# A change to a kernel

A Trainium2 kernel in raw Bass. Each change is traced through the code before it is run; then its result is given, and at the end why.

## The inputs

From the reference program:

~~~python
D_MODEL = 1024
BATCH = 1
SEQ = 512
DEPTH = 2
GRID_W = 64
CTX_LEN = 256
HEAD_DIM = 64
NA_HEADS = 4
NA_ROWS = 8
NA_COLS = 16
MLA_HEADS = 4
MLA_Q_LORA = 256
MLA_KV_LORA = 192
MLA_NOPE = 64
MLA_ROPE = 32
MLA_V = 64
SG_GROUPS = 4
SG_CHUNK = 128
SG_WIDTH = 256
GQA_HEADS = 4
GQA_KV_HEADS = 2
N_BRANCH = 4
BRANCH_WIDTH = 256
FFN_DIM = 2816
CONV_WIDTH = 3
Q_BLOCK = 128
ROPE_THETA = 10000.0
EPS = 1e-6
NEG_INF = -1e30
NA_IN = 3 * NA_HEADS * HEAD_DIM
MLA_IN = MLA_Q_LORA + MLA_KV_LORA + MLA_ROPE
SG_IN = 2 * SG_WIDTH
GQA_IN = (GQA_HEADS + 2 * GQA_KV_HEADS) * HEAD_DIM
IN_WIDTH = NA_IN + MLA_IN + SG_IN + GQA_IN
kernel_name = "hybrid_natten_mla_gmlp_gqa_diffusion_block"
~~~

The reference program's inputs, by name, type and shape:

~~~text
x: float32 [1, 512, 1024]
c: float32 [1, 1024]
ctx: float32 [1, 256, 1024]
c_ctx: float32 [1024]
w_ada: float32 [2, 1024, 6144]
b_ada: float32 [2, 6144]
w_in: float32 [2, 1024, 2272]
na_q_norm: float32 [2, 64]
na_k_norm: float32 [2, 64]
na_rpb: float32 [2, 4, 15, 31]
mla_cq_norm: float32 [2, 256]
mla_ckv_norm: float32 [2, 192]
mla_w_uq: float32 [2, 256, 384]
mla_w_ukv: float32 [2, 192, 512]
mla_q_norm: float32 [2, 96]
mla_k_norm: float32 [2, 96]
sg_v_norm: float32 [2, 256]
sg_w_s: float32 [2, 4, 128, 128]
sg_b_s: float32 [2, 4, 128]
gqa_q_norm: float32 [2, 64]
gqa_k_norm: float32 [2, 64]
w_branch: float32 [2, 4, 256, 1024]
w_gate: float32 [2, 4, 1024, 1024]
b_gate: float32 [2, 4, 1024]
w_out: float32 [2, 1024, 1024]
w_up: float32 [2, 1024, 5632]
conv_w: float32 [2, 3, 5632]
conv_b: float32 [2, 5632]
w_down: float32 [2, 2816, 1024]
~~~

## The kernel

This version passes the check below. Parts that the changes do not touch are left out, as marked.

~~~python
from contextlib import ExitStack
import concourse.bass as bass
from concourse import mybir
F32 = mybir.dt.float32
F32R = mybir.dt.float32r
ALU = mybir.AluOpType
ACT = mybir.ActivationFunctionType
AX = mybir.AxisListType
P = 128
D = 1024
KT = D // P
SEQ, CTX = 512, 256
T = SEQ + CTX
DEPTH = 2
# ... lines 15 to 17 left out
FFN_T = 22
GROUPS = (8, 8, 6)
NBR = 4
BW = KT * P
# ... lines 22 to 30 left out
ADA_T = 6 * KT
ADA_1 = 2 * KT
ADA_SLOTS = 7
C_NAQ, C_NAK, C_GQ, C_GK, C_MQ, C_MK, C_CQ, C_CKV, C_BG = 0, 1, 2, 3, 4, 5, 6, 8, 10
C_W0, C_W1, C_W2, C_CB = (C_BG + NBR * KT + 2 * FFN_T * i for i in range(4))
N_PAR = C_CB + 2 * FFN_T
M_ONE, M_256, M_192, M_64, M_MLA, M_ID = range(6)
SH1, SC1, G1, SH2, SC2, G2 = (KT * i for i in range(6))
PH_ADA, PH_NORM1, PH_MLA, PH_NA, PH_GS, PH_SG, PH_MERGE, PH_OUT, PH_NORM2, PH_FFN = 0, 1, 2, 4, 6, 8, 9, 10, 11, 12
PHASES = PH_FFN + 2 * len(GROUPS)
ROT_MLA = [(i // 16) * 16 + (i + 8) % 16 for i in range(32)]
ROT_GQA = [(i + 16) % 32 for i in range(32)]
# ... lines 43 to 49 stand in the diff
sg_u sg_sq sg_y0 sg_step sg_vn sg_mix sg_add sg_o sg_hi sg_lo
br_copy gate_sig gate_mul gate_add y_hi y_lo out_add
up_lin up_tap up_conv up_act up_mul up_hi up_lo down_add""".split()
class Base:
# ... lines 54 to 57 left out
    def advance(self, **counts):
        for name, n in counts.items():
# ... lines 60 to 65 stand in the diff
    out = []
    for h in range(NHEAD):
# ... lines 68 to 73 left out
        if width(l) == T:
# ... lines 75 to 78 left out
    def __init__(self, to, src, rows, w, gain, idx=0, rope=None, z=None):
        self.to, self.src, self.rows, self.w, self.gain, self.idx, self.rope = to, src, rows, w, gain, idx, rope
# ... lines 81 to 111 left out
    return dict(sq=sum(len(i.src) for i in its), ss=len(its), y0=len(its), newton=3 * len(its),
                in_zn=sum(i.z for i in its), in_hi=4 * (kind == "mla"), in_lo=4 * (kind == "mla"),
                rope_step=4 * sum(i.rope is not None for i in its), kr_copy=3 * (kind == "mla"),
                sub_gemm=7 * (kind == "mla"), h_perm=2 * KT * (kind == "na"), tok_copy=2 if kind == "gs" else 1, sg_u=2 * (kind == "gs"))
def att_counts(kind, l):
    ts = tasks(kind, l)
    n = len(ts)
    return dict(scores=n, s_max=n, s_nm=n, s_exp=n, s_rinv=n, s_norm=n, s_tr=n, s_pt=n, s_pv=n, s_hi=n, s_lo=n,
                s_tab=sum(t[3] is not None for t in ts))
def norm_counts():
    return dict(sq=KT, ss=KT, y0=1, newton=3, norm_u=KT, norm_v=KT, norm_hi=KT, norm_lo=KT)
MERGE_COUNTS = dict(sub_gemm=3 * KT, br_copy=NBR * KT, gate_sig=NBR * KT, gate_mul=NBR * KT,
                    gate_add=(NBR - 1) * KT, y_hi=KT, y_lo=KT)
# ... lines 125 to 131 stand in the diff
    with es:
        def sb(name, shape, dt=F32):
            return es.enter_context(nc.sbuf_tensor(name, shape, dt))
        def sem(name):
            return es.enter_context(nc.semaphore(name))
        XY = sb("XY", [P, KT * T])
        H_hi, H_lo = sb("H_hi", [P, KT, T], F32R), sb("H_lo", [P, KT, T], F32R)
        F_hi, F_lo = sb("F_hi", [P, KT, T], F32R), sb("F_lo", [P, KT, T], F32R)
        W_st = sb("W_st", [P, 2, BW])
# ... lines 141 to 148 stand in the diff
        SM = sb("SM", [P, 64])
        PS = es.enter_context(nc.psum_tensor("PS", [P, 4096], F32))
# ... lines 151 to 153 left out
        PB = [XY[:, 3584 + T * i:3584 + T * (i + 1)] for i in range(2)]
        PT = [XY[:, 5120:5120 + T], TM[:, 0, :]]
        SQ = [TM[:, 0, :], TM[:, 1, :]]
        Y0, RT, TT = TM[:, 2, :], TM[:, 3, :], TM[:, 4, :]
        def ra(at, a, b):
            return RA[:, at:at + a * b].rearrange("p (a b) -> p a b", a=a)
        MQ, MK, MV = ra(0, 4, T), ra(3072, 4, T), ra(6144, 6, 256)
        NQ, NK, NV = ra(0, 2, T), ra(1536, 2, T), ra(3072, 6, 256)
        GQ, GK, GV = ra(0, 2, T), ra(1536, 1, T), ra(2304, 6, P)
        SV, SU = ra(3072, 6, 256), ra(4608, 2, T)
# ... lines 164 to 171 stand in the diff
        def bank(i):
            return PS[:, 512 * i:512 * i + 512]
# ... lines 174 to 202 left out
                return MK[r0:r1, 0, :]
            return {"mq": MQ, "mk": MK, "nq": NQ, "nk": NK, "gq": GQ, "gk": GK}[it.to][r0:r1, it.idx, :]
# ... lines 205 to 211 stand in the diff
                eng.wait_ge(S[name], value)
        def begin(eng, n, *others):
            for o in others:
                wait(eng, "phase_" + o, n)
# ... lines 216 to 224 left out
        @block.sync
        def _(sp):
            def load(b, slot, first=False):
                if not first:
                    sp.wait_ge(S["w_hi"], b - 1)
                    sp.wait_ge(S["w_lo"], b - 1)
                sp.dma_start(W_st[:, slot, :], w_all[bass.ds(b, 1), :, :].rearrange("a p n -> (a p) n")
                             ).then_inc(w_loaded[slot], 16)
            sp.dma_start(CC[:, :, :], cc_in).then_inc(S["cc_loaded"], 16)
# ... lines 234 to 240 stand in the diff
            load(1, 1, first=True)
            with sp.Fori(1, N_BLOCKS // 2) as i:
                for u in range(2):
                    load(i * 2 + u, u)
            sp.wait_ge(S["phase_dve"], PHASES * DEPTH)
            sp.dma_start(out, X3[:, :, 0:SEQ]).then_inc(S["out_stored"], 16)
# ... lines 247 to 262 stand in the diff
            for l in range(DEPTH):
                p0 = PHASES * l
                if l:
                    begin(pool, p0, "pe", "act", "dve")
                    pool.dma_start(PAR[:, :], par[l]).then_inc(S["par_loaded"], 16)
                    pool.dma_start(x_spill, XY[:, :]).then_inc(S["x_spilled"], 16)
                pool.dma_start(SGG[:, :], sg_gain[l]).then_inc(S["sg_loaded"], 16)
                pool.dma_start(SGW[:, :, :], sg_ws[l]).then_inc(S["sg_loaded"], 16)
                pool.dma_start(SGB[:, :, :], sg_bs[l]).then_inc(S["sg_loaded"], 16)
                if l:
                    pool.wait_ge(S["x_spilled"], 16)
# ... lines 274 to 286 stand in the diff
            done = [0]
            def mm(o, lhsT, rhs, start, stop):
# ... lines 289 to 292 left out
            def gemm(pi, w, slot, terms):
                n = len(terms)
                for k, (c, r, m, hi, lo) in enumerate(terms):
                    for q, (x, y) in enumerate(((W_hi, hi), (W_hi, lo), (W_lo, hi))):
                        for s0, sn in segs(w):
                            ins = mm(pair(pi)[0:m, s0:s0 + sn], x[0:r, slot, c:c + m], y[0:r, s0:s0 + sn],
# ... lines 299 to 302 left out
            H_TERMS = [(P * k, P, P, H_hi[:, k, :], H_lo[:, k, :]) for k in range(KT)]
            def ada_tile(o, w):
# ... lines 305 to 313 stand in the diff
                    pe.wait_ge(ada_loaded[j % ADA_SLOTS], 16 * (j // ADA_SLOTS + 1))
                    ada_tile(PS[:, 2 * j:2 * j + 2], ADA_W[j % ADA_SLOTS]).then_inc(S["ada_used"], 1)
            def norm(ph, w):
                begin(pe, ph, "act", "dve")
                for k in range(KT):
                    pe.wait_ge(S["sq"], base["sq"] + k + 1)
                    for s0, sn in segs(w):
                        ins = mm(pair(3)[:, s0:s0 + sn], MT[:, M_ONE, :], SQ[k % 2][:, s0:s0 + sn],
                                 k == 0, k == KT - 1)
                    ins.then_inc(S["ss"], 1)
                base.advance(**norm_counts())
            def statistic(its, i):
# ... lines 326 to 328 left out
                wait(pe, "newton", base["newton"] + 3 * i)
# ... lines 330 to 335 left out
            def in_phase(kind, l, ph):
                begin(pe, ph, "act", "dve")
                its, b0 = items(kind, l), done[0]
                widths = tile_widths(kind, l)
                for what, t in events(kind):
# ... lines 341 to 343 left out
                    if t >= 3:
                        i = max(n for n, x in enumerate(its) if any(s[0] == t - 3 for s in x.src))
                        pe.wait_ge(S["in_zn"], base["in_zn"] + sum(x.z for x in its[:i + 1]))
                    bk, is_last = block_of(kind, t)
                    slot = (b0 + bk) % 2
# ... lines 349 to 357 left out
                    gemm(t % 3, widths[t], slot, terms).then_inc(S["block_done" if is_last else "sub_gemm"], 1)
                if kind == "na":
                    pe.wait_ge(S["h_perm"], base["h_perm"] + 2 * KT)
                pe.wait_ge(S["in_zn"], base["in_zn"] + sum(x.z for x in its))
# ... lines 362 to 387 left out
                if kind == "gs":
                    pe.wait_ge(S["tok_copy"], base["tok_copy"] + 2)
                    for t in range(2):
                        b = done[0]
                        have_block(b)
                        gemm(t, width(l), b % 2, H_TERMS).then_inc(S["block_done"], 1)
                        done[0] += 1
                base.advance(**in_counts(kind, l))
            def attention(kind, l, ph):
                begin(pe, ph, "act", "dve")
                ts = tasks(kind, l)
                def scores(j):
                    h, q0, keys, _ = ts[j]
                    wait(pe, "s_exp", base["s_exp"] + j - 1 if j >= 2 else 0)
# ... lines 402 to 412 left out
                def transposes(j):
                    pe.wait_ge(S["s_norm"], base["s_norm"] + j + 1)
                    wait(pe, "s_pt", base["s_pt"] + j)
                    for t in range(sum(n for _, n in ts[j][2]) // P):
                        ins = nc.tensor.transpose(pair(2)[:, P * t:P * t + P], PB[j % 2][:, P * t:P * t + P],
                                                  MT[:, M_ID, :])
                    ins.then_inc(S["s_tr"], 1)
                def values(j):
                    h, q0, keys, _ = ts[j]
                    pe.wait_ge(S["s_pt"], base["s_pt"] + j + 1)
                    wait(pe, "s_lo", base["s_lo"] + j - 1 if j >= 2 else 0)
                    _, _, v, c, o0, _ = operands(kind, h)
                    kts = [(k0 + a) // P for k0, n in keys for a in range(0, n, P)]
                    for t, kt in enumerate(kts):
                        ins = mm(bank(6 + j % 2)[o0:o0 + HD, 0:P], v[:, kt, c:c + HD], PT[j % 2][:, P * t:P * t + P],
                                 t == 0, t == len(kts) - 1)
# ... lines 429 to 441 stand in the diff
                n_ch = width(l) // P
                pe.wait_ge(S["sg_vn"], base["sg_vn"] + n_ch)
                for g in range(2):
                    for n in range(n_ch):
                        for e in range(2):
                            gg = 2 * g + e
                            ins = mm(pair(g)[HD * e:HD * e + HD, P * n:P * n + P], SV[:, n, HD * gg:HD * gg + HD],
                                     SGW[:, gg, :], True, True)
                    ins.then_inc(S["sg_mix"], 1)
# ... lines 451 to 457 stand in the diff
                        have_block(i * 10 + b)
                        for r in range(NBR):
                            wait(pe, "br_copy", i * 8 + (base["br_copy"] + NBR * u + r - 1))
                            gemm(2 + r % 2, w, b % 2, f_terms([256 * r, 256 * r + P], 2 * r)).then_inc(
                                S["sub_gemm" if r < NBR - 1 else "block_done"], 1)
                        for r in range(NBR):
# ... lines 464 to 472 stand in the diff
                base.advance(**MERGE_COUNTS)
            def out_tiles(w, k_tiles, free):
                b0 = done[0]
                def body(i, _):
                    for u in range(2):
                        have_block(i * 2 + (b0 + u))
                        wait(pe, free, i * 2 + (base[free] + u - 1))
                        gemm(u, w, (b0 + u) % 2, f_terms([P * k for k in range(k_tiles)], 0)).then_inc(
                            S["block_done"], 1)
                repeat(pe, KT // 2, body)
                done[0] += KT
                base.advance(**{free: KT})
            def ffn(l, ph):
                w = width(l)
                for g, n in enumerate(GROUPS):
                    begin(pe, ph + 2 * g, "act", "dve")
                    b0 = done[0]
                    def body(i, _):
# ... lines 491 to 498 stand in the diff
                    base.advance(**up_counts(w, n))
                    end(pe, "pe")
                    begin(pe, ph + 2 * g + 1, "act", "dve")
# ... lines 502 to 504 left out
            for l in range(DEPTH):
                p0, w = PHASES * l, width(l)
# ... lines 507 to 528 left out
        def _(act):
            base = Base()
            done = [0]
            def op(o, i, func, **kw):
                return nc.scalar.activation(o, i, func, **kw)
            def split_hi(b, slot, n_loads):
                act.wait_ge(w_loaded[slot], n_loads)
                op(W_hi[:, slot, :], W_st[:, slot, :], ACT.Copy).then_inc(S["w_hi"], 1)
            def used(i, per, b, stop=False):
                act.wait_ge(S["block_done"], i * per + (b + 1))
                if not stop:
                    split_hi(None, b % 2, i * (8 * per) + 16 * ((b + 2) // 2 + 1))
            def norm(ph, w, sc, sh):
                begin(act, ph, "pe", "dve")
                for k in range(KT):
                    if k >= 2:
                        act.wait_ge(S["ss"], base["ss"] + k - 1)
                    op(SQ[k % 2][:, 0:w], X3[:, k, 0:w], ACT.Square).then_inc(S["sq"], 1)
                act.wait_ge(S["ss"], base["ss"] + KT)
                op(Y0[:, 0:w], pair(3, w), ACT.Abs_reciprocal_sqrt, bias=EPSB).then_inc(S["y0"], 1)
                act.wait_ge(S["newton"], base["newton"] + 3)
                for k in range(KT):
                    v = (Y0, TT)[k % 2]
                    act.wait_ge(S["norm_u"], base["norm_u"] + k + 1)
                    if k >= 2:
                        act.wait_ge(S["norm_lo"], base["norm_lo"] + k - 1)
                    for c, (s0, sn) in enumerate(segs(w)):
                        ins = op(v[:, s0:s0 + sn], SQ[k % 2][:, s0:s0 + sn], ACT.Identity,
                                 scale=MOD[:, c, sc + k:sc + k + 1], bias=MOD[:, c, sh + k:sh + k + 1])
                    ins.then_inc(S["norm_v"], 1)
                    act.wait_ge(S["norm_v"], base["norm_v"] + k + 1)
                    op(H_hi[:, k, 0:w], v[:, 0:w], ACT.Copy).then_inc(S["norm_hi"], 1)
                base.advance(**norm_counts())
            def in_phase(kind, l, ph):
                begin(act, ph, "pe", "dve")
                its, b0 = items(kind, l), done[0]
                n_hi = 0
                for what, t in events(kind):
# ... lines 567 to 591 left out
                    wait(act, "newton", base["newton"] + 3 * t)
# ... lines 593 to 607 left out
                if kind == "gs":
                    op(GV[:, :, :], BANKS[:, :, 0:P], ACT.Copy).then_inc(S["tok_copy"], 1)
                    op(SV[:, :, :], BANKS[:, :, P:P + 256], ACT.Gelu_apprx_tanh).then_inc(S["tok_copy"], 1)
                    for t in range(2):
                        used(0, 0, done[0])
                        op(SU[:, t, 0:width(l)], pair(t, width(l)), ACT.Gelu_apprx_tanh).then_inc(S["sg_u"], 1)
# ... lines 614 to 617 left out
            def attention(kind, l, ph):
                begin(act, ph, "pe", "dve")
                ts = tasks(kind, l)
                scale = MLA_K ** -0.5 if kind == "mla" else HD ** -0.5
                def exp(j):
                    n = sum(x[1] for x in ts[j][2])
                    act.wait_ge(S["s_nm"], base["s_nm"] + j + 1)
                    if j >= 2:
                        act.wait_ge(S["s_tr"], base["s_tr"] + j - 1)
                    op(PB[j % 2][:, 0:n], pair(j % 2, n), ACT.Exp, scale=scale, bias=SM[:, 36 + j % 4:37 + j % 4],
                       accum_out=SM[:, 40 + j % 4:41 + j % 4]).then_inc(S["s_exp"], 1)
                def store_hi(j):
                    act.wait_ge(S["s_pv"], base["s_pv"] + j + 1)
# ... lines 631 to 648 stand in the diff
                n_ch = width(l) // P
                for n in range(n_ch):
                    op(TM[:, n // 3, 256 * (n % 3):256 * (n % 3) + 256], SV[:, n, :], ACT.Square, accum_out=SM[:, n:n + 1]).then_inc(S["sg_sq"], 1)
# ... lines 652 to 654 left out
                w = width(l)
                for g in range(2):
                    act.wait_ge(S["sg_o"], base["sg_o"] + g + 1)
                    op(F_hi[:, 4 + g, 0:w], TM[:, 2 + g, 0:w], ACT.Copy).then_inc(S["sg_hi"], 1)
                base.advance(sg_sq=n_ch, sg_y0=1, sg_o=2, sg_hi=2)
# ... lines 660 to 668 stand in the diff
                            else:
                                used(i, 10, b)
                            wait(act, "gate_mul", i * 8 + (base["gate_mul"] + NBR * (u - 1) + r + 1)
                                 if not isinstance(i, int) or u else 0)
                            op(BR[:, r, 0:w], pair(2 + r % 2, w), ACT.Copy).then_inc(S["br_copy"], 1)
                        for r in range(NBR):
                            b += 1
                            used(i, 10, b)
                            wait(act, "gate_mul", i * 8 + (base["gate_mul"] + NBR * u + r - 1)
                                 if not isinstance(i, int) or u or r > 1 else 0)
                            op(SIG[:, r % 2, 0:w], pair(r % 2, w), ACT.Sigmoid,
                               bias=PAR[:, bass.ds(i * 2 + (u + C_BG + KT * r), 1)]).then_inc(S["gate_sig"], 1)
                repeat(act, KT // 2, body)
                done[0] += B_MERGE
# ... lines 683 to 686 left out
            def out_tiles(last_phase=False):
                b0 = done[0]
# ... lines 689 to 693 left out
            def ffn(l, ph):
                w = width(l)
                for g, n in enumerate(GROUPS):
                    begin(act, ph + 2 * g, "pe", "dve")
                    b0, t0 = done[0], sum(GROUPS[:g])
                    def body(i, _):
                        for u in range(4):
                            used(i, 4, b0 + u)
                            s, gate = u // 2, u % 2
                            wait(act, "up_lo", i * 2 + (base["up_lo"] + s - 1) if not isinstance(i, int) else 0)
                            col = u // 2 + t0 + FFN_T * gate
                            op((UA, UG)[gate][:, s, 0:w], pair(u, w), ACT.Identity,
                               scale=PAR[:, bass.ds(i * 2 + (C_W1 + col), 1)],
                               bias=PAR[:, bass.ds(i * 2 + (C_CB + col), 1)]).then_inc(S["up_lin"], 1)
                            if gate:
                                act.wait_ge(S["up_conv"], i * 4 + (base["up_conv"] + u + 1))
                                op(UG[:, s, 0:w], UG[:, s, 0:w], ACT.Silu).then_inc(S["up_act"], 1)
# ... lines 711 to 718 left out
                    out_tiles(l == DEPTH - 1 and g == len(GROUPS) - 1)
                    end(act, "act")
            act.wait_ge(S["cc_loaded"], 16)
            op(CC[:, :, :], CC[:, :, :], ACT.Silu).then_inc(S["silu_c"], 1)
# ... lines 723 to 725 left out
            act.wait_ge(S["x_loaded"], 16)
            act.wait_ge(S["phase_dve"], 1)
# ... lines 728 to 734 stand in the diff
                    end(act, "act")
                    attention(kind, l, p0 + ph + 1)
                    end(act, "act")
                gating(l, p0 + PH_SG)
                end(act, "act")
                merge(l, p0 + PH_MERGE)
                end(act, "act")
                begin(act, p0 + PH_OUT, "pe", "dve")
# ... lines 743 to 748 left out
        def _(dve):
            base = Base()
            done = [0]
            def tt(o, a, b, f):
                return nc.vector.tensor_tensor(o, a, b, f)
# ... lines 754 to 757 left out
            def split_lo(slot, n_hi):
                dve.wait_ge(S["w_hi"], n_hi)
                sub(W_lo[:, slot, :], W_st[:, slot, :], W_hi[:, slot, :]).then_inc(S["w_lo"], 1)
            def used(i, per, b, stop=False):
                dve.wait_ge(S["block_done"], i * per + (b + 1))
                if not stop:
                    split_lo(b % 2, i * per + (b + 3))
            def newton(r0, r1, w, n, ss):
# ... lines 766 to 769 left out
                stt(t, m, EPS, y, ALU.add, ALU.mult).then_inc(S["newton"], 1)
                dve.wait_ge(S["newton"], b + 1)
                stt(t, t, -0.5, y, ALU.mult, ALU.mult).then_inc(S["newton"], 1)
                dve.wait_ge(S["newton"], b + 2)
                stt(t, t, 1.5, y, ALU.add, ALU.mult).then_inc(S["newton"], 1)
                dve.wait_ge(S["newton"], b + 3)
            n_mod = [0]
            def one_plus_scale(c):
                nc.vector.tensor_scalar_add(MOD[:, :, c:c + KT], MOD[:, :, c:c + KT], 1.0).then_inc(S["mod_step"], 1)
                n_mod[0] += 1
                dve.wait_ge(S["mod_step"], n_mod[0])
            def ada():
                dve.wait_ge(S["adab_loaded"], 16)
# ... lines 783 to 796 stand in the diff
                def lo(k):
                    dve.wait_ge(S["norm_hi"], base["norm_hi"] + k + 1)
                    sub(H_lo[:, k, 0:w], (Y0, TT)[k % 2][:, 0:w], H_hi[:, k, 0:w]).then_inc(S["norm_lo"], 1)
                for k in range(KT):
                    wait(dve, "norm_v", base["norm_v"] + k - 1 if k >= 2 else 0)
                    tt(SQ[k % 2][:, 0:w], X3[:, k, 0:w], RT[:, 0:w], ALU.mult).then_inc(S["norm_u"], 1)
                    if k:
                        lo(k - 1)
                lo(KT - 1)
                base.advance(**norm_counts())
            def in_phase(kind, l, ph):
                begin(dve, ph, "pe", "act")
                its, b0 = items(kind, l), done[0]
                z = n_lo = n_rope = 0
                for what, t in events(kind):
# ... lines 812 to 825 left out
                    wait(dve, "in_zn", base["in_zn"] + z)
                    newton(r0, r1, it.w, t, base["ss"] + t + 1)
                    for q, (tile, s0, s1, _) in enumerate(it.src):
                        src, d = pair(tile % 3), dest(it)
                        gain = PAR[s0:s1, it.gain + q:it.gain + q + 1]
                        if it.to in ("cq", "ckv"):
                            wait(dve, "in_lo", base["in_lo"] + n_lo)
# ... lines 833 to 839 left out
                        elif kind == "na":
                            stt(colmajor(d[:, 0:SEQ]), rowmajor(src[r0:r1, 0:SEQ]), gain, rowmajor(RT[r0:r1, 0:SEQ]),
                                ALU.mult, ALU.mult).then_inc(S["in_zn"], 1)
# ... lines 843 to 850 left out
                    if it.rope is not None:
# ... lines 852 to 856 left out
                        wait(dve, "in_lo", base["in_lo"] + n_lo)
                        nc.vector.stream_shuffle(s, dl, ROT_MLA if it.rope else ROT_GQA).then_inc(S["rope_step"], 1)
                        dve.wait_ge(S["rope_step"], n + 1)
                        tt(s, s, ROPE[r0:r1, it.rope + 1, :], ALU.mult).then_inc(S["rope_step"], 1)
                        tt(dl, dl, ROPE[r0:r1, it.rope, :], ALU.mult).then_inc(S["rope_step"], 1)
                        dve.wait_ge(S["rope_step"], n + 3)
                        tt(dl, dl, s, ALU.add).then_inc(S["rope_step"], 1)
                        dve.wait_ge(S["rope_step"], n + 4)
                        n_rope += 1
                if kind == "mla":
                    dve.wait_ge(S["bias_loaded"], 16 * (l + 1))
                    dve.wait_ge(S["mask_loaded"], 16 * (l + 1))
                    for h in range(NHEAD):
                        tt(TAB[:, h, :], TAB[:, h, :], MASK, ALU.add).then_inc(S["mask_step"], 1)
# ... lines 871 to 876 left out
            def attention(kind, l, ph):
                begin(dve, ph, "pe", "act")
                ts = tasks(kind, l)
                scale = MLA_K ** -0.5 if kind == "mla" else HD ** -0.5
                n_tab = [0]
                def maximum(j):
                    h, _, keys, tc = ts[j]
                    n = sum(x[1] for x in keys)
                    dve.wait_ge(S["scores"], base["scores"] + j + 1)
                    if tc is not None:
                        m, n_tab[0] = keys[0][1], n_tab[0] + 1
                        stt(pair(j % 2, m), TAB[:, h, tc:tc + m], 1.0 / scale, pair(j % 2, m), ALU.mult, ALU.add
                            ).then_inc(S["s_tab"], 1)
                        dve.wait_ge(S["s_tab"], base["s_tab"] + n_tab[0])
                    nc.vector.reduce_max(SM[:, 32 + j % 4:33 + j % 4], pair(j % 2, n), AX.X).then_inc(S["s_max"], 1)
                    dve.wait_ge(S["s_max"], base["s_max"] + j + 1)
                    nc.vector.tensor_scalar_mul(SM[:, 36 + j % 4:37 + j % 4], SM[:, 32 + j % 4:33 + j % 4], -scale
                                                ).then_inc(S["s_nm"], 1)
                def store_lo(j):
                    dve.wait_ge(S["s_hi"], base["s_hi"] + j + 1)
                    _, _, _, _, o0, ft = operands(kind, ts[j][0])
# ... lines 898 to 913 stand in the diff
                        store_lo(j - 1)
                store_lo(len(ts) - 1)
                base.advance(**att_counts(kind, l))
            def gating(l, ph):
                begin(dve, ph, "pe", "act")
                w, n_ch = width(l), width(l) // P
# ... lines 920 to 934 left out
                for g in range(2):
                    dve.wait_ge(S["sg_mix"], base["sg_mix"] + g + 1)
                    o = TM[:, 2 + g, 0:w]
                    step(tt(o.rearrange("p (n q) -> p n q", q=P), pair(g, w).rearrange("p (n q) -> p n q", q=P),
                            SGB[:, g:g + 1, :].to_broadcast([P, n_ch, P]), ALU.add))
                    tt(o, o, SU[:, g, 0:w], ALU.mult).then_inc(S["sg_o"], 1)
                for g in range(2):
                    dve.wait_ge(S["sg_hi"], base["sg_hi"] + g + 1)
                    sub(F_lo[:, 4 + g, 0:w], TM[:, 2 + g, 0:w], F_hi[:, 4 + g, 0:w]).then_inc(S["sg_lo"], 1)
# ... lines 944 to 971 stand in the diff
                    sub(F_lo[:, k, 0:w], X3[:, k, 0:w], F_hi[:, k, 0:w]).then_inc(S["y_lo"], 1)
                base.advance(**MERGE_COUNTS)
            def out_tiles(w, gate, name, last_phase=False):
                b0 = done[0]
                def body(i, final):
                    for u in range(2):
                        used(i, 2, b0 + u, stop=final)
                        for c, (s0, sn) in enumerate(segs(w)):
                            x = XY[:, bass.ds(i * (2 * T) + (u * T + s0), sn)]
# ... lines 981 to 986 left out
            def ffn(l, ph):
                w = width(l)
                taps = 2 * len(segs(w)) - 1
                for g, n in enumerate(GROUPS):
                    begin(dve, ph + 2 * g, "pe", "act")
                    b0, t0 = done[0], sum(GROUPS[:g])
                    def body(i, _):
                        for u in range(4):
                            used(i, 4, b0 + u)
                            s, gate = u // 2, u % 2
# ... lines 997 to 1004 stand in the diff
                                for cw, oo, ii in ((C_W0, (s0 + 1, e), (s0, e - 1)), (C_W2, (s0, e - 1), (s0 + 1, e))):
                                    ins = stt(o[:, oo[0]:oo[1]], ps[:, ii[0]:ii[1]],
                                              PAR[:, bass.ds(i * 2 + (cw + col), 1)], o[:, oo[0]:oo[1]],
                                              ALU.mult, ALU.add)
# ... lines 1009 to 1013 left out
                            if gate:
                                dve.wait_ge(S["up_conv"], i * 4 + (base["up_conv"] + u + 1))
                                dve.wait_ge(S["up_act"], i * 2 + (base["up_act"] + s + 1))
                                tt(UA[:, s, 0:w], UA[:, s, 0:w], UG[:, s, 0:w], ALU.mult).then_inc(S["up_mul"], 1)
# ... lines 1018 to 1026 left out
                    begin(dve, ph + 2 * g + 1, "pe", "act")
                    out_tiles(w, G2, "down_add", l == DEPTH - 1 and g == len(GROUPS) - 1)
# ... lines 1029 to 1032 left out
                split_lo(b, b + 1)
            for l in range(DEPTH):
# ... lines 1035 to 1043 stand in the diff
                end(dve, "dve")
                for kind, ph in (("mla", PH_MLA), ("na", PH_NA), ("gs", PH_GS)):
                    in_phase(kind, l, p0 + ph)
                    end(dve, "dve")
                    attention(kind, l, p0 + ph + 1)
                    end(dve, "dve")
                gating(l, p0 + PH_SG)
# ... lines 1051 to 1054 left out
                dve.wait_ge(S["x_reloaded"], 16 * (l + 1))
# ... lines 1056 to 1060 left out
def kernel(**inputs):
# ... lines 1062 to 1065 left out
    f = np.float32
    def feat(v):
        return v.reshape(-1, P, v.shape[-1]).transpose(1, 0, 2)
    def pad_rows(v, n):
        return np.concatenate([v, np.zeros((n - v.shape[0],) + v.shape[1:], f)], 0)
    def col_tile(w):
        return feat(w).reshape(P, -1)
    def fill(w):
# ... lines 1074 to 1082 stand in the diff
    kc, kr = np.arange(384) // 8, np.arange(384) % 8
    dr = kr[None, :] - qr[:, None] + 7
    def window(query0, key0, n):
        q, k = query0 + qc[:, None], key0 + kc[None, :n]
        start = np.clip(q - 8, 0, GRID_W - 16)
        ok = (k >= start) & (k < start + 16)
        return np.clip(k - q + 15, 0, 30), np.where(ok, 0.0, -1e30).astype(f)
    wins = [window(0, 0, 256), window(16, 0, 384), window(48, 32, 256)]
    mask_na = np.concatenate([m for _, m in wins], 1)
# ... lines 1092 to 1145 left out
    t = np.arange(SEQ)
    rope = np.zeros((P, 4, SEQ), f)
    for e, (first, dim, rows) in enumerate(((0, HD, P), (64, 32, 96))):
        half = dim // 4
        inv = f(10000.0) ** (-np.arange(half, dtype=f) / f(half))
        for p in range(first, rows):
            d = (p - first) % dim
            pos = (t // GRID_W if d < dim // 2 else t % GRID_W).astype(f)
# ... lines 1154 to 1160 stand in the diff
    args = {}
    for name in arrays:
        arrays[name] = np.ascontiguousarray(arrays[name], dtype=f)
        args[name] = nc.dram_tensor(name, arrays[name].shape, F32, kind="ExternalInput").ap()
    out = nc.dram_tensor("out", (P, KT, SEQ), F32, kind="ExternalOutput").ap()
    hybrid_backbone_kernel(nc, out=out, **args)
    r = run_bass_kernel_spmd(nc, [arrays], core_ids=[0])
    return r.results[0]["out"].transpose(2, 1, 0).reshape(1, SEQ, D)
~~~

## The check

Each version is built for the chip and then run in the instruction-level simulator with its race detector on. The run must end, and the outputs must be finite and agree with the reference within bounds. A version can fail by a data race, a semaphore race, a deadlock, NaN or inf, wrong values, a read of memory that it has not written, or a refusal by the build. The simulator fills memory that was never written with NaN and refuses most reads of bytes that still belong to an earlier tile.

## Change 1, to the kernel above

~~~diff
--- before.py
+++ after.py
@@ -43,7 +43,7 @@
 SIGNALS = """
 w_hi w_lo block_done sub_gemm phase_pe phase_act phase_dve
 ada_used mod_step silu_c cc_loaded par_loaded const_loaded sg_loaded bias_loaded mask_loaded mask_step
-adab_loaded rider_used rider_read x_loaded x_reloaded x_spilled out_stored
+adab_loaded cb_loaded cb_silu mod_acc x_loaded x_reloaded x_spilled out_stored
 sq ss y0 newton norm_u norm_v norm_hi norm_lo
 in_zn in_hi in_lo h_perm rope_step kr_copy tok_done tok_copy
 scores s_tab s_max s_nm s_exp s_rinv s_norm s_tr s_pt s_pv s_hi s_lo
@@ -60,6 +60,8 @@
             self.v[name] = self.v.get(name, 0) + n
 def width(l):
     return T if l < DEPTH - 1 else SEQ
+def mod_tiles(l):
+    return (ADA_T, 2) if l < DEPTH - 1 else (ADA_T - ADA_1, 1)
 def segs(w):
     return [(0, SEQ), (SEQ, CTX)] if w == T else [(0, SEQ)]
 def tasks(kind, l):
@@ -125,7 +127,7 @@
 def up_counts(w, n):
     return dict(up_lin=2 * n, up_tap=(2 * len(segs(w)) - 1) * 2 * n, up_conv=2 * n, up_act=n, up_mul=n, up_hi=n,
                 up_lo=n)
-def hybrid_backbone_kernel(nc, x_in, cc_in, w_ada, w_all, par, sg_gain, sg_ws, sg_bs, bias_na, mask_na,
+def hybrid_backbone_kernel(nc, x_in, cc_in, cb_in, w_ada, w_mod, w_all, par, sg_gain, sg_ws, sg_bs, bias_na, mask_na,
                            adab_in, mats_in, rope_in, out):
     x_spill = nc.dram_tensor("x_spill", (P, KT * T), F32, kind="Internal").ap()
     es = ExitStack()
@@ -141,8 +143,8 @@
         W_hi, W_lo = sb("W_hi", [P, 2, BW], F32R), sb("W_lo", [P, 2, BW], F32R)
         RA = sb("RA", [P, 7680])
         TM = sb("TM", [P, 5, T])
-        PAR, MOD = sb("PAR", [P, N_PAR]), sb("MOD", [P, 2, ADA_T])
-        CC, ADAB = sb("CC", [P, KT, 2]), sb("ADAB", [P, DEPTH, ADA_T])
+        PAR, MOD = sb("PAR", [P, N_PAR]), sb("MOD", [P, 2, ADA_T + ADA_1])
+        CC, ADAB = sb("CC", [P, KT, 2]), sb("ADAB", [P, DEPTH * ADA_T])
         SGG, SGW, SGB = sb("SGG", [P, 256]), sb("SGW", [P, NHEAD, P]), sb("SGB", [P, 2, P])
         MT = sb("MT", [P, 6, P])
         ROPE = sb("ROPE", [P, 4, SEQ])
@@ -164,8 +166,10 @@
         BR, SIG = ra(0, NBR, T), ra(3072, 2, T)
         UA, UG = ra(0, 2, T), ra(1536, 2, T)
         ADA_W = [RA[:, BW * i:BW * (i + 1)] for i in range(ADA_SLOTS)]
-        RIDER_W = [RA[:, 4608 + BW * i:4608 + BW * (i + 1)] for i in range(2)]
-        RIDER = slice(T, T + 2)
+        TMF = TM[:, :, :].rearrange("p a t -> p (a t)")
+        MOD_W = [RA[:, 4608:4608 + BW], TMF[:, 0:BW]]
+        CB = [RA[:, 6656:6656 + BW], RA[:, 5632:5632 + BW]]
+        MOD_P = TMF[:, BW:2 * BW]
         BANKS = PS[:, 0:6 * 512].rearrange("p (b n) -> p b n", b=6)
         def pair(i, w=T):
             return PS[:, 1024 * i:1024 * i + w]
@@ -205,7 +209,7 @@
         S = {n: sem(n) for n in SIGNALS}
         w_loaded = [sem("w_loaded0"), sem("w_loaded1")]
         ada_loaded = [sem(f"ada_loaded{i}") for i in range(ADA_SLOTS)]
-        rider_loaded = [sem("rider_loaded0"), sem("rider_loaded1")]
+        mod_loaded = [sem("mod_loaded0"), sem("mod_loaded1")]
         block = es.enter_context(nc.Block())
         def wait(eng, name, value):
             if not isinstance(value, int) or value > 0:
@@ -234,7 +238,7 @@
             for j in range(ADA_1):
                 if j >= ADA_SLOTS:
                     sp.wait_ge(S["ada_used"], j - ADA_SLOTS + 1)
-                sp.dma_start(ADA_W[j % ADA_SLOTS], w_ada[0, j]).then_inc(ada_loaded[j % ADA_SLOTS], 16)
+                sp.dma_start(ADA_W[j % ADA_SLOTS], w_ada[j]).then_inc(ada_loaded[j % ADA_SLOTS], 16)
                 if j == 3:
                     sp.dma_start(XY[:, :], x_in).then_inc(S["x_loaded"], 16)
             load(0, 0, first=True)
@@ -247,16 +251,18 @@
             sp.wait_ge(S["out_stored"], 16)
         @block.gpsimd
         def _(pool):
-            def riders(n0, n, block):
+            def load_mod(q, j):
+                pool.dma_start(MOD_W[q], w_mod[bass.ds(j, 1), :, :].rearrange("a p n -> (a p) n")
+                               ).then_inc(mod_loaded[q], 16)
+            def modulation(l):
+                n, streams = mod_tiles(l)
                 for q in range(2):
-                    pool.dma_start(RIDER_W[q], block(q)).then_inc(rider_loaded[q], 16)
+                    load_mod(q, ADA_1 + ADA_T * l + q)
                 with pool.Fori(1, n // 2) as i:
                     for q in range(2):
-                        pool.wait_ge(S["rider_used"], i * 2 + (n0 + q - 1))
-                        pool.dma_start(RIDER_W[q], block(i * 2 + q)).then_inc(rider_loaded[q], 16)
-            def rider_block(l, j0):
-                return lambda j: w_ada[l, bass.ds(j + j0, 1)].rearrange("a p n -> (a p) n")
-            pool.dma_start(ADAB[:, :, :], adab_in).then_inc(S["adab_loaded"], 16)
+                        pool.wait_ge(S["mod_acc"], i * (2 * streams) + (2 * ADA_T * l + streams * (q - 1)))
+                        load_mod(q, i * 2 + (ADA_1 + ADA_T * l + q))
+            pool.dma_start(ADAB[:, :], adab_in).then_inc(S["adab_loaded"], 16)
             pool.dma_start(PAR[:, :], par[0]).then_inc(S["par_loaded"], 16)
             pool.dma_start(MT[:, :, :], mats_in).then_inc(S["const_loaded"], 16)
             pool.dma_start(ROPE[:, :, :], rope_in).then_inc(S["const_loaded"], 16)
@@ -274,13 +280,14 @@
                 begin(pool, p0 + PH_NORM1 + 1, "act", "dve")
                 pool.dma_start(TAB, bias_na[l]).then_inc(S["bias_loaded"], 16)
                 pool.dma_start(MASK, mask_na).then_inc(S["mask_loaded"], 16)
+                begin(pool, p0 + PH_NA, "pe", "act", "dve")
+                pool.dma_start(CB[0], cb_in[0]).then_inc(S["cb_loaded"], 16)
                 begin(pool, p0 + PH_MERGE, "pe", "act", "dve")
-                riders((ADA_T * l), ADA_T - ADA_1, rider_block(l, ADA_1))
+                if l < DEPTH - 1:
+                    pool.dma_start(CB[1], cb_in[1]).then_inc(S["cb_loaded"], 16)
+                modulation(l)
                 begin(pool, p0 + PH_MERGE + 1, "act", "dve")
                 pool.dma_start(XY[:, :], x_in if l == 0 else x_spill).then_inc(S["x_reloaded"], 16)
-                if l < DEPTH - 1:
-                    begin(pool, p0 + PH_FFN, "pe", "act", "dve")
-                    riders(ADA_T * (l + 1) - ADA_1, ADA_1, rider_block(l + 1, 0))
         @block.tensor
         def _(pe):
             base = Base()
@@ -305,9 +312,6 @@
                 for k in range(KT):
                     ins = mm(o, w[:, P * k:P * k + P], CC[:, k, :], k == 0, k == KT - 1)
                 return ins
-            def rider(pi, slot, loads):
-                pe.wait_ge(rider_loaded[slot], loads)
-                ada_tile(pair(pi, 1024)[:, RIDER], RIDER_W[slot]).then_inc(S["rider_used"], 1)
             def ada():
                 pe.wait_ge(S["silu_c"], 1)
                 for j in range(ADA_1):
@@ -429,13 +433,13 @@
                     ins.then_inc(S["s_pv"], 1)
                 scores(0)
                 scores(1)
+                transposes(0)
                 for j in range(len(ts)):
-                    transposes(j)
-                    if j:
-                        values(j - 1)
                     if j + 2 < len(ts):
                         scores(j + 2)
-                values(len(ts) - 1)
+                    if j + 1 < len(ts):
+                        transposes(j + 1)
+                    values(j)
                 base.advance(**att_counts(kind, l))
             def gating(l, ph):
                 begin(pe, ph, "act", "dve")
@@ -451,7 +455,7 @@
                 base.advance(sg_vn=n_ch, sg_mix=2)
             def merge(l, ph):
                 begin(pe, ph, "act", "dve")
-                w, b0, n0 = width(l), done[0], ADA_T * l
+                w, b0 = width(l), done[0]
                 def body(i, _):
                     for u in range(2):
                         b = b0 + (NBR + 1) * u
@@ -464,9 +468,6 @@
                             b += 1
                             have_block(i * 10 + b)
                             wait(pe, "gate_sig", i * 8 + (base["gate_sig"] + NBR * u + r - 1))
-                            wait(pe, "rider_read", i * 8 + (n0 + NBR * u + r - 1)
-                                 if not isinstance(i, int) or u or r > 1 else 0)
-                            rider(r % 2, r % 2, i * 64 + (8 * n0 + 16 * (2 * u + r // 2 + 1)))
                             gemm(r % 2, w, b % 2, H_TERMS).then_inc(S["block_done"], 1)
                 repeat(pe, KT // 2, body)
                 done[0] += B_MERGE
@@ -491,8 +492,6 @@
                         for u in range(4):
                             have_block(i * 4 + (b0 + u))
                             wait(pe, "up_conv", i * 4 + (base["up_conv"] + u - 3))
-                            if g == 0 and l < DEPTH - 1:
-                                rider(u, u % 2, i * 32 + (8 * (ADA_T * (l + 1) - ADA_1) + 16 * (u // 2 + 1)))
                             gemm(u, w, (b0 + u) % 2, H_TERMS).then_inc(S["block_done"], 1)
                     repeat(pe, n // 2, body)
                     done[0] += 2 * n
@@ -631,18 +630,20 @@
                     _, _, _, _, o0, ft = operands(kind, ts[j][0])
                     q0 = ts[j][1]
                     op(f_store(F_hi, ft, o0, q0, kind), ps_out(j, o0, q0, kind), ACT.Copy).then_inc(S["s_hi"], 1)
-                exp(0)
-                exp(1)
-                for j in range(len(ts)):
+                def copy_pt(j):
                     n = sum(x[1] for x in ts[j][2])
                     act.wait_ge(S["s_tr"], base["s_tr"] + j + 1)
                     wait(act, "s_pv", base["s_pv"] + j - 1 if j >= 2 else 0)
                     op(PT[j % 2][:, 0:n], pair(2, n), ACT.Copy).then_inc(S["s_pt"], 1)
+                exp(0)
+                exp(1)
+                copy_pt(0)
+                for j in range(len(ts)):
+                    if j + 1 < len(ts):
+                        copy_pt(j + 1)
                     if j + 2 < len(ts):
                         exp(j + 2)
-                    if j:
-                        store_hi(j - 1)
-                store_hi(len(ts) - 1)
+                    store_hi(j)
                 base.advance(**att_counts(kind, l))
             def gating(l, ph):
                 begin(act, ph, "pe", "dve")
@@ -660,9 +661,15 @@
             def merge(l, ph):
                 begin(act, ph, "pe", "dve")
                 w, b0 = width(l), done[0]
+                def silu_c(c):
+                    act.wait_ge(S["cb_loaded"], 16 * (2 * l + c + 1))
+                    op(CB[c], CB[c], ACT.Silu).then_inc(S["cb_silu"], 1)
+                silu_c(0)
                 def body(i, _):
                     for u in range(2):
                         b = b0 + (NBR + 1) * u
+                        if isinstance(i, int) and u == 1 and l < DEPTH - 1:
+                            silu_c(1)
                         for r in range(NBR):
                             if r < NBR - 1:
                                 act.wait_ge(S["sub_gemm"], i * 6 + (base["sub_gemm"] + 3 * u + r + 1))
@@ -728,7 +735,7 @@
             for l in range(DEPTH):
                 p0, w = PHASES * l, width(l)
                 end(act, "act")
-                norm(p0 + PH_NORM1, T, SC1, SH1)
+                norm(p0 + PH_NORM1, T, SC1 + ADA_T * l, SH1 + ADA_T * l)
                 end(act, "act")
                 for kind, ph in (("mla", PH_MLA), ("na", PH_NA), ("gs", PH_GS)):
                     in_phase(kind, l, p0 + ph)
@@ -783,14 +790,17 @@
                 dve.wait_ge(S["ada_used"], ADA_1)
                 v = PS[:, 0:2 * ADA_1].rearrange("p (j c) -> p c j", c=2)
                 for c in range(2):
-                    tt(MOD[:, c, 0:ADA_1], v[:, c, :], ADAB[:, 0, 0:ADA_1], ALU.add).then_inc(S["mod_step"], 1)
+                    tt(MOD[:, c, 0:ADA_1], v[:, c, :], ADAB[:, 0:ADA_1], ALU.add).then_inc(S["mod_step"], 1)
                 n_mod[0] += 2
                 dve.wait_ge(S["mod_step"], n_mod[0])
-            def rider(pi, l, j, used):
-                dve.wait_ge(S["rider_used"], used)
-                nc.vector.tensor_scalar_add(MOD[:, :, bass.ds(j, 1)].rearrange("p c a -> p (c a)"),
-                                            pair(pi, 1024)[:, RIDER], ADAB[:, l, bass.ds(j, 1)]
-                                            ).then_inc(S["rider_read"], 1)
+            def add_ada_bias(l):
+                n, streams = mod_tiles(l)
+                dve.wait_ge(S["mod_acc"], 2 * ADA_T * l + streams * n)
+                for c in range(streams):
+                    m, b0 = MOD[:, c, ADA_1:ADA_1 + n], ADA_T * l + ADA_1
+                    tt(m, m, ADAB[:, b0:b0 + n], ALU.add).then_inc(S["mod_step"], 1)
+                    n_mod[0] += 1
+                dve.wait_ge(S["mod_step"], n_mod[0])
             def norm(ph, w):
                 begin(dve, ph, "pe", "act")
                 newton(0, P, w, 0, base["ss"] + KT)
@@ -898,16 +908,19 @@
                     q0 = ts[j][1]
                     sub(f_store(F_lo, ft, o0, q0, kind), ps_out(j, o0, q0, kind), f_store(F_hi, ft, o0, q0, kind)
                         ).then_inc(S["s_lo"], 1)
-                maximum(0)
-                maximum(1)
-                for j in range(len(ts)):
-                    h, q0, keys, _ = ts[j]
-                    n = sum(x[1] for x in keys)
+                def normalise(j):
+                    n = sum(x[1] for x in ts[j][2])
                     dve.wait_ge(S["s_exp"], base["s_exp"] + j + 1)
                     r = SM[:, 44 + j % 4:45 + j % 4]
                     nc.vector.reciprocal(r, SM[:, 40 + j % 4:41 + j % 4]).then_inc(S["s_rinv"], 1)
                     dve.wait_ge(S["s_rinv"], base["s_rinv"] + j + 1)
                     nc.vector.tensor_scalar_mul(PB[j % 2][:, 0:n], PB[j % 2][:, 0:n], r).then_inc(S["s_norm"], 1)
+                maximum(0)
+                maximum(1)
+                normalise(0)
+                for j in range(len(ts)):
+                    if j + 1 < len(ts):
+                        normalise(j + 1)
                     if j + 2 < len(ts):
                         maximum(j + 2)
                     if j:
@@ -944,28 +957,41 @@
                 base.advance(sg_step=c[0] - base["sg_step"], sg_y0=1, sg_vn=n_ch, sg_mix=2, sg_o=2, sg_hi=2, sg_lo=2)
             def merge(l, ph):
                 begin(dve, ph, "pe", "act")
-                w, b0, n0 = width(l), done[0], ADA_T * l
+                w, b0 = width(l), done[0]
+                n_mod_tiles, streams = mod_tiles(l)
+                per = 2 * n_mod_tiles // KT
+                def mod_tile(i, s):
+                    dve.wait_ge(mod_loaded[s % 2], i * (8 * per) + (8 * ADA_T * l + 16 * (s // 2 + 1)))
+                    for c in range(streams):
+                        if isinstance(i, int) and s == 0:
+                            dve.wait_ge(S["cb_silu"], 2 * l + c + 1)
+                        wait(dve, "mod_acc", i * (per * streams) + (2 * ADA_T * l + streams * s + c))
+                        nc.vector.tensor_tensor_reduce(MOD_P, MOD_W[s % 2], CB[c], 1.0, 0.0, ALU.mult, ALU.add,
+                                                       MOD[:, c, bass.ds(i * per + (ADA_1 + s), 1)]
+                                                       ).then_inc(S["mod_acc"], 1)
                 def body(i, _):
                     for u in range(2):
                         b = b0 + (NBR + 1) * u
                         y = XY[:, bass.ds(i * (2 * T) + u * T, w)]
                         used(i, 10, b)
+                        for s in range(NBR, per // 2):
+                            mod_tile(i, u * (per // 2) + s - NBR)
                         for r in range(NBR):
                             b += 1
                             used(i, 10, b)
                             dve.wait_ge(S["gate_sig"], i * 8 + (base["gate_sig"] + NBR * u + r + 1))
                             dve.wait_ge(S["br_copy"], i * 8 + (base["br_copy"] + NBR * u + r + 1))
                             t = TM[:, 3 + r % 2, 0:w] if r else y
-                            rider(r % 2, l, i * 8 + (ADA_1 + NBR * u + r), i * 8 + (n0 + NBR * u + r + 1))
                             tt(t, SIG[:, r % 2, 0:w], BR[:, r, 0:w], ALU.mult).then_inc(S["gate_mul"], 1)
                             if r:
                                 dve.wait_ge(S["gate_mul"], i * 8 + (base["gate_mul"] + NBR * u + r + 1))
                                 if r > 1:
                                     dve.wait_ge(S["gate_add"], i * 6 + (base["gate_add"] + 3 * u + r - 1))
                                 tt(y, y, t, ALU.add).then_inc(S["gate_add"], 1)
+                            mod_tile(i, (u + 1) * (per // 2) - NBR + r)
                 repeat(dve, KT // 2, body)
                 done[0] += B_MERGE
-                dve.wait_ge(S["rider_read"], ADA_T * l + ADA_T - ADA_1)
+                add_ada_bias(l)
                 one_plus_scale(SC2)
                 for k in range(KT):
                     dve.wait_ge(S["y_hi"], base["y_hi"] + k + 1)
@@ -997,8 +1023,6 @@
                             col = u // 2 + t0 + FFN_T * gate
                             o, ps = (UA, UG)[gate][:, s, :], pair(u)
                             dve.wait_ge(S["up_lin"], i * 4 + (base["up_lin"] + u + 1))
-                            if g == 0 and l < DEPTH - 1:
-                                rider(u, l + 1, i * 4 + u, i * 4 + (ADA_T * (l + 1) - ADA_1 + u + 1))
                             k = 0
                             for s0, sn in segs(w):
                                 e = s0 + sn
@@ -1035,9 +1059,7 @@
                 p0, w = PHASES * l, width(l)
                 if l == 0:
                     ada()
-                else:
-                    dve.wait_ge(S["rider_read"], ADA_T * l)
-                one_plus_scale(SC1)
+                one_plus_scale(SC1 + ADA_T * l)
                 dve.wait_ge(S["par_loaded"], 16 * (l + 1))
                 end(dve, "dve")
                 norm(p0 + PH_NORM1, T)
@@ -1074,9 +1096,10 @@
         return np.concatenate([w, np.zeros((P, BW - w.shape[1]), f)], 1)
     x_in = np.concatenate([feat(a["x"][0].T), feat(a["ctx"][0].T)], 2).reshape(P, KT * T)
     cc_in = np.stack([feat(a["c"].T)[..., 0], feat(a["c_ctx"][:, None])[..., 0]], 2)
-    w_ada = np.stack([np.stack([col_tile(a["w_ada"][l][:, P * j:P * j + P]) for j in range(ADA_T)])
-                      for l in range(DEPTH)])
-    adab_in = np.stack([a["b_ada"][l].reshape(-1, P).T for l in range(DEPTH)], 1)
+    w_ada = np.stack([col_tile(a["w_ada"][0][:, P * j:P * j + P]) for j in range(ADA_1)])
+    w_mod = np.concatenate([a["w_ada"][l].T.reshape(ADA_T, P, D) for l in range(DEPTH)])
+    cb_in = np.stack([np.tile(a["c"], (P, 1)), np.tile(a["c_ctx"], (P, 1))])
+    adab_in = np.concatenate([a["b_ada"][l].reshape(-1, P).T for l in range(DEPTH)], 1)
     blocks, pars, sgg, sgw, sgb, bias = [], [], [], [], [], []
     o_mla, o_sg, o_gqa = 768, 768 + 480, 768 + 480 + 512
     qc, qr = np.arange(P) // 8, np.arange(P) % 8
@@ -1154,7 +1177,7 @@
             ang = pos * inv[d % half]
             sign = -1 if d % (dim // 2) < half else 1
             rope[p, 2 * e], rope[p, 2 * e + 1] = np.cos(ang), sign * np.sin(ang)
-    arrays = dict(x_in=x_in, cc_in=cc_in, w_ada=w_ada, w_all=np.stack(blocks), par=np.stack(pars),
+    arrays = dict(x_in=x_in, cc_in=cc_in, cb_in=cb_in, w_ada=w_ada, w_mod=w_mod, w_all=np.stack(blocks), par=np.stack(pars),
                   sg_gain=np.stack(sgg), sg_ws=np.stack(sgw), sg_bs=np.stack(sgb), bias_na=np.stack(bias),
                   mask_na=mask_na, adab_in=adab_in, mats_in=mats.transpose(1, 0, 2), rope_in=rope)
     nc = bacc.Bacc("TRN2", target_bir_lowering=False, num_devices=1)
~~~

### Trace

1. Hunks in order.
   - SIGNALS: `rider_used rider_read` become `cb_loaded cb_silu mod_acc`.
   - `mod_tiles(l)`: (48, 2) for l=0, (32, 1) for l=1.
   - Signature: adds `cb_in` and `w_mod`.
   - MOD grows to 64 columns per stream. ADAB becomes flat, 96 columns.
   - `MOD_W`, `CB` and `MOD_P` are views of RA and TM. `rider_loaded` becomes `mod_loaded`.
   - SP: `w_ada[j]`.
   - Pool: `load_mod`, `modulation`, CB loads at PH_NA and PH_MERGE. The FFN riders go.
   - PE: rider matmuls and their `rider_read` wait go. Attention order changes.
   - ACT: `copy_pt` runs one ahead. `silu_c(0)` precedes the merge body and `silu_c(1)` sits at u==1. Norm1 columns shift by 48l.
   - DVE: `add_ada_bias`, `normalise` one ahead, `mod_tile` in merge, riders removed from ffn.
   - Host: new array layouts.

2. Space in the views. RA is 7680 wide: `MOD_W[0]` 4608:5632, CB[1] 5632:6656, CB[0] 6656:7680. Merge's own BR is 0:3072 and SIG 3072:4608, so these are disjoint. TMF 0:1024 is `MOD_W[1]` and 1024:2048 is `MOD_P`, while merge's `TM[:, 3 + r % 2]` starts at 2304. CB[0] loads after `begin(pool, p0 + PH_NA, "pe", "act", "dve")`, so MV (6144:7680) of MLA is finished. Printed NA and GS views end at 4608, and SU at 6144, all below 6656. TAB's address is in left-out lines.

3. Columns. For l=0 tiles s=0..47 fill MOD 16..63 from `w_mod` rows 16..63. The last 16 are layer 1's shift and scale, read as `SC1 + ADA_T * l` = 56 and `SH1` + 48 = 48. For l=1 rows 64..95 fill MOD 16..47. Bias slices are ADAB 16:64 and 64:96. `one_plus_scale(SC2)` touches stream 1 at l=1 too, where layer 0's values remain written. The indices agree.

4. Pool counts. For l=0, i=1, q=0 the wait is 4+0-2 = 2, which is tile 0's two streams; q=1 gives 4. A middle trip, i=12, q=0, waits 46, which is tiles 0..22 in both streams and so includes tile 22, the previous user of slot 0. The last, i=23, q=1, waits 92 = 46 tiles, covering tile 45. At l=1 the base is 96, equal to 2·48. Per-slot loads at l=0 are 24·16 = 384 = `8 * ADA_T`. The slot reuse is closed by these values.

5. Could reordered attention lock?
   - PE: scores 0, 1, transposes 0, then scores(j+2), transposes(j+1), values(j).
   - ACT: exp 0, 1, copy 0, then copy(j+1), exp(j+2), store_hi(j).
   - DVE: max 0, 1, normalise 0, then normalise(j+1), max(j+2), store_lo(j-1).
   - At j=0 transposes(1) needs `s_norm` 2 and `s_pt` 1. Normalise(1) needs exp(1), and copy(0) needs transposes(0); all are earlier.
   - values(2) needs `s_lo` 1, which DVE gives at j=1 after max(3), whose scores(3) PE issues at j=1.
   - copy(3) needs `s_pv` 2, given by values(1), also earlier.
   - exp(j+2) overwrites PB[j%2] after `s_tr` j+1, and transposes(j+1) overwrites pair(2) after `s_pt` j+1.
   - At the last j, no score or transpose is issued and values(j) has its copy. No cycle here.

6. Merge at l=0, first trip. The guards `isinstance(i, int)` select trip 0; `repeat` itself is in left-out lines, but without an integer first trip those guards have no purpose. On DVE per = 2·48//8 = 12, so `range(NBR, per // 2)` is range(4, 6). At u=0, after `used(i, 10, b)`, `mod_tile(0, 0)` and `mod_tile(0, 1)` run before any gate product.

7. Inside `mod_tile(0, 0)`, streams=2. For c=0 the wait is `cb_silu` ≥ 1. ACT gives it in `silu_c(0)` ahead of the body, after `cb_loaded` ≥ 16. For c=1 the wait is `cb_silu` ≥ 2l+c+1 = 2. Which ACT instruction gives the second increment? Only `silu_c(1)`, guarded by `isinstance(i, int) and u == 1`, so ACT must first finish all of u=0.

8. Can ACT finish u=0 without DVE? In its first r loop the `gate_mul` wait is 0 at i=0, u=0, so four `br_copy` can be issued given PE's products. In the second loop r=0 and r=1 are exempt. At r=2 the guard `r > 1` is true and the value is `base["gate_mul"] + NBR * u + r - 1` = 0+0+2-1 = 1. So ACT needs the first `gate_mul`.

9. DVE's first `gate_mul` is `tt(t, SIG..., ALU.mult).then_inc(S["gate_mul"], 1)` at r=0. It stands after the two early mod tiles in DVE program order, and the DVE is held at `cb_silu` ≥ 2. So DVE waits for ACT's second silu, and ACT at r=2 waits for DVE's first product. No other line increments `cb_silu` or `gate_mul`. The Trainium skill states the VectorE and ScalarE queues are strict FIFO, so neither can pass its wait.

10. Might the CB[1] load matter? Pool issues it at PH_MERGE before `modulation`, and that DMA waits on neither ACT nor DVE beyond the phase. It can land, yet ACT never reaches its silu. PE, too, cannot help: it ends up stopped behind missing `gate_sig` or weight splits.

11. A second suspicion: both CB loads share `cb_loaded`, and at l=0 ACT's wait for 16 can be reached while CB[1]'s increments arrive. The Trainium skill warns that two DMAs in flight on one semaphore can fill each other's count. CB[0] was issued at PH_NA, four phases earlier, but no printed wait proves it landed. This is a possible fault depending on timing, or a detector complaint, whereas step 9 holds on every schedule.

12. The `mod_acc` wait before each reduction orders reuse of `MOD_P`, and in layer 0 `add_ada_bias` waits for 96 before reading MOD. `tensor_tensor_reduce` has SBUF operands only, all starting at partition 0; its builder rules are not shown.

13. Ranking: the ACT/DVE cycle in layer 0's first merge trip is certain; the shared `cb_loaded` count is second and only possible. The forecast is that the run stops with ACT waiting for `gate_mul` 1 and DVE for `cb_silu` 2.

Verdict before the run: it deadlocks (chance of passing: 3 in 100).

### Result

The version failed with a semaphore race.

~~~text
SemaphoreRace: Activation (I-10581) waits for semaphore $118 cb_loaded >= 16, which can be met by Pool (I-127) (incremented it to 16) and also by Pool (I-131) (incremented it to 32): on hardware the wait may pass after either.
~~~

## Trying a fix

Step 11 found this: Activation I-10581 is `silu_c(0)` at 16; I-127 loads CB[0], and I-131 loads CB[1] to 32, unordered after it. Pool must wait between them. Step 9's hidden lock also needs `silu_c(1)` before the body, ahead of ACT's `gate_mul` waits.

~~~diff
--- before.py
+++ after.py
@@ -285,4 +285,5 @@
                 begin(pool, p0 + PH_MERGE, "pe", "act", "dve")
                 if l < DEPTH - 1:
+                    pool.wait_ge(S["cb_loaded"], 16 * (2 * l + 1))
                     pool.dma_start(CB[1], cb_in[1]).then_inc(S["cb_loaded"], 16)
                 modulation(l)
@@ -666,9 +667,9 @@
                     op(CB[c], CB[c], ACT.Silu).then_inc(S["cb_silu"], 1)
                 silu_c(0)
+                if l < DEPTH - 1:
+                    silu_c(1)
                 def body(i, _):
                     for u in range(2):
                         b = b0 + (NBR + 1) * u
-                        if isinstance(i, int) and u == 1 and l < DEPTH - 1:
-                            silu_c(1)
                         for r in range(NBR):
                             if r < NBR - 1:
~~~

The new Pool wait places the increment to 32 after the increment to 16, so ACT's first wait has one meaning. Both silus then precede every `gate_mul` wait, which opens the DVE's `cb_silu` 2 wait. The later load waits for layer 1's phases and makes 48. The remaining risk is a third fault in the reduction or in a left-out view, neither of which the stopped run may have reached. Chance of passing: 86 in 100.

The patched version passed the check.

The pass confirms that the Pool wait removes the ambiguous count and that no lock remains; it was a simulator run, not one on a chip. The patch cures the fault. It gives up some overlap: CB[1]'s load and the modulation loads wait for CB[0] to land, and ACT's first `br_copy` in layer 0 now waits for CB[1] too. The Pool wait was not run without the move of `silu_c(1)`, so the lock itself was never observed.

## Why change 1 failed

The rule that decides the case: a later increment is safe if it is ordered after the wait, or after the increments which that wait counts. The Trainium skill's page on DMA has the hardware side: two DMAs in flight on one semaphore can fill each other's count. Before the change no CB load existed, and `cc_loaded` had a single DMA.

The second fault has its own rule. Queues run in program order, so an engine must not wait for a signal that another engine gives only after a wait on the first one's later work. The old riders had no silu inside merge.

On the chip the shared count could go wrong, since by that page all 16 engines of a DMA issued from Pool each post +1. A stale CB[0] was possible though unlikely, given how early its load was issued; this was not run.

The trace in hindsight. Step 11 reached the reported pair but called it "a possible fault depending on timing, or a detector complaint", and step 13 ranked it second and forecast the deadlock as the stop, which is false. It was assumed that a schedule-dependent race is met after a certain deadlock. The printed order says otherwise: `silu_c(0)` stands before `body` in ACT's merge, so its ambiguous wait precedes the cycle, and a race check needs no unlucky timing. Step 11 also counts wrongly: `PH_NA` is 4 and `PH_MERGE` is 9, five phases apart.

The cycle of steps 7 to 9 still follows from the code, given an integer first trip in `repeat`, which is left out, but no run shows it, because the semaphore race was reported first. Step 13 also names ACT's stopping point too surely. At r=2 `used(i, 10, b)` stands before the `gate_mul` wait, and the low half of that block's weights is split by DVE only after its early mod tiles. If the left-out `have_block` waits for that split, ACT stops at `block_done`; the cycle is closed either way. The patched version lacks it, since ACT does both silus ahead of the body. The counts of step 4 and the attention order of step 5 hold, and the pass agrees with them.

To carry over. When a change puts two DMAs on one semaphore and a wait counts only the first, check that the second is issued only after that wait, or after the first has landed. Rank a semaphore race by where its wait stands in program order, ahead of a deadlock further on.
